# A change to a kernel

A Trainium2 kernel in raw Bass. Each change is traced through the code before it is run; then its result is given, and at the end why.

## The inputs

From the reference program:

~~~python
D_MODEL = 1024
BATCH = 1
SEQ = 512
DEPTH = 2
DEC_BATCH = 1
DEC_SEQ = 256
PAST_LEN = 128
GRID_W = 64
N_BRANCH = 3
BRANCH_WIDTH = D_MODEL // 2
ROPE_THETA = 10000.0
EPS = 1e-6
NEG = -1e30
A_QK_DIM = 64
A_V_DIM = 2 * A_QK_DIM
A_HEADS = BRANCH_WIDTH // A_V_DIM
A_QK_WIDTH = 2 * A_HEADS * A_QK_DIM
Q_BLOCK = 128
B_HEAD_DIM = 64
B_HEADS = BRANCH_WIDTH // B_HEAD_DIM
NA_KH = 8
NA_KW = 16
C_GROUPS = ((128, 1), (512, 4), (2048, 16))
C_HEAD_DIM = 128
C_HEADS_PER_GROUP = BRANCH_WIDTH // C_HEAD_DIM
C_HEADS = len(C_GROUPS) * C_HEADS_PER_GROUP
C_QKV_WIDTH = C_HEADS * C_HEAD_DIM
C_QBLOCK = 64
COL_A_Q = 0
COL_A_K = COL_A_Q + A_QK_WIDTH
COL_A_V = COL_A_K + A_QK_WIDTH
COL_B_Q = COL_A_V + BRANCH_WIDTH
COL_B_K = COL_B_Q + BRANCH_WIDTH
COL_B_V = COL_B_K + BRANCH_WIDTH
COL_C_Q = COL_B_V + BRANCH_WIDTH
COL_C_K = COL_C_Q + C_QKV_WIDTH
COL_C_V = COL_C_K + C_QKV_WIDTH
COL_Z = COL_C_V + C_QKV_WIDTH
COL_G = COL_Z + N_BRANCH * BRANCH_WIDTH
def setup_inputs(seed: int = 0) -> dict:
    key = jax.random.key(seed)
    ks = jax.random.split(key, 22)
    f32 = jnp.float32
    def nrm(k, shape, s):
        return jax.random.normal(k, shape, f32) * s
    def gain(k, shape):
        return 1.0 + 0.02 * jax.random.normal(k, shape, f32)
    return {
        'x_prompt': nrm(ks[0], (BATCH, SEQ, D_MODEL), 1.0),
        'x_sample': nrm(ks[1], (DEC_BATCH, DEC_SEQ, D_MODEL), 1.0),
        'c_prompt': nrm(ks[2], (BATCH, D_MODEL), 1.0),
        'c_sample': nrm(ks[3], (DEC_BATCH, D_MODEL), 1.0),
        'ln_g': gain(ks[4], (DEPTH, D_MODEL)),
        'w_ada': nrm(ks[5], (DEPTH, D_MODEL, 3 * D_MODEL), D_MODEL ** -0.5),
        'b_ada': nrm(ks[6], (DEPTH, 3 * D_MODEL), 0.02),
        'w_in': nrm(ks[7], (DEPTH, D_MODEL, IN_WIDTH), D_MODEL ** -0.5),
        'qn_a': gain(ks[8], (DEPTH, A_QK_DIM)),
        'kn_a': gain(ks[9], (DEPTH, A_QK_DIM)),
        'lam_q1': nrm(ks[10], (DEPTH, A_QK_DIM), 0.1),
        'lam_k1': nrm(ks[11], (DEPTH, A_QK_DIM), 0.1),
        'lam_q2': nrm(ks[12], (DEPTH, A_QK_DIM), 0.1),
        'lam_k2': nrm(ks[13], (DEPTH, A_QK_DIM), 0.1),
        'subln_a': gain(ks[14], (DEPTH, A_V_DIM)),
        'qn_b': gain(ks[15], (DEPTH, B_HEAD_DIM)),
        'kn_b': gain(ks[16], (DEPTH, B_HEAD_DIM)),
        'rpb_b': nrm(ks[17], (DEPTH, B_HEADS, 2 * NA_KH - 1, 2 * NA_KW - 1), 0.1),
        'qn_c': gain(ks[18], (DEPTH, C_HEAD_DIM)),
        'kn_c': gain(ks[19], (DEPTH, C_HEAD_DIM)),
        'w_br': nrm(ks[20], (DEPTH, N_BRANCH, BRANCH_WIDTH, D_MODEL), BRANCH_WIDTH ** -0.5),
        'w_out': nrm(ks[21], (DEPTH, D_MODEL, D_MODEL), D_MODEL ** -0.5),
    }
def setup_inputs(seed=0):
    import zlib
    import numpy as np
    out = dict(_drawn_inputs(seed))
    spreads = {}
    factors = {'ln_g': 6.128,
     'qn_a': 8.0,
     'kn_a': 8.0,
     'lam_q1': 8.0,
     'lam_k1': 8.0,
     'lam_q2': 16.746,
     'lam_k2': 4.44,
     'subln_a': 8.0,
     'qn_b': 8.0,
     'kn_b': 8.0,
     'rpb_b': 8.0,
     'qn_c': 8.0,
     'kn_c': 8.0}
    for name, (base, spread) in spreads.items():
        noise = np.random.default_rng([zlib.crc32(name.encode()), seed]).standard_normal(out[name].shape)
        drawn = base * np.exp(spread * noise) if base else spread * noise
        out[name] = __import__('jax').numpy.asarray(drawn.astype(out[name].dtype))
    for name, factor in factors.items():
        out[name] = (out[name] * factor).astype(out[name].dtype)
    return out
~~~

## The kernel

This version passes the check below. Parts that the changes do not touch are left out, as marked.

~~~python
from contextlib import ExitStack
import math
import numpy as np
import concourse.bass as bass
from concourse import mybir
F32 = mybir.dt.float32
F32R = mybir.dt.float32r
BF16 = mybir.dt.bfloat16
U16 = mybir.dt.uint16
ALU = mybir.AluOpType
ACT = mybir.ActivationFunctionType
AX = mybir.AxisListType
P = 128
D = 1024
DEPTH = 2
SEQ, DEC = 512, 256
TOK = SEQ + DEC
KC = D // P
BW = D // 2
HK = BW // P
TILES = TOK // P
GRID_W = 64
NA_KH, NA_KW = 8, 16
EPS = 1e-6
# ... lines 25 to 30 left out
SEGS = dict(A=4, B=4, C=2)
# ... lines 32 to 45 left out
OUTPUTS = ([(f, half) for f in range(4) for half in range(2)] + [(f, 0) for f in range(4, KC)]
           + [(f, 1) for f in range(4, KC)])
PROMPT_OUT = OUTPUTS.index((KC - 1, 0))
AHEAD = 2
def layer_units(l):
    out, ada = [], [("a", l, e) for e in range(ADA_GROUPS[l])]
    def head(kind, h, g=0, middle=False):
# ... lines 53 to 76 left out
LAYER_UNITS = [layer_units(l) for l in range(DEPTH)]
UNITS = [u for units in LAYER_UNITS for u in units]
# ... lines 79 to 93 left out
        _, l, kind, h, g, t = u
# ... lines 95 to 107 left out
OPENED = [opened(u) for u in UNITS]
ATT = [a for a in OPENED if a is not None]
AT_TILE = {a: n for n, a in enumerate(OPENED)}
ATT_AT = {a: n for n, a in enumerate(ATT)}
assert len(ATT) == len(set(ATT)) == DEPTH * 3 * HEADS * TILES
def turned_events():
    out = []
    for n, u in enumerate(UNITS):
        if n >= 3 and OPENED[n - 3] is not None and OPENED[n - 3][1] == "A":
            out.append(("y", OPENED[n - 3]))
        if n >= 2 and UNITS[n - 2][0] in "qa":
            out.append(("t", UNITS[n - 2]))
# ... lines 120 to 128 left out
FIRST_USE, LAST_USE = {}, {}
for _n, _u in enumerate(UNITS):
    for _p in pieces_of(_u):
        FIRST_USE.setdefault(_p, _n)
        LAST_USE[_p] = _n
PIECES = list(FIRST_USE)
SLOT_OF, BEFORE_IN_SLOT = {}, {}
_held = [None] * RING
for _p in PIECES:
    _b = min(range(RING), key=lambda b: LAST_USE[_held[b]] if _held[b] else -1)
    SLOT_OF[_p], BEFORE_IN_SLOT[_p], _held[_b] = _b, _held[_b], _p
# ... lines 140 to 146 stand in the diff
        if p in BY_NORM:
            continue
# ... lines 149 to 162 stand in the diff
        self.order = list(events)
        self.value = {e: unit * (n + 1) for n, e in enumerate(self.order)}
        self.told = 0
    def at(self, event):
        return self.sem, self.value[event]
    def inc(self, event):
        assert self.order[self.told] == event, (self.order[self.told], event)
        self.told += 1
        return self.sem, self.unit
def build(nc, x_in, c_in, w, w_mod, w_first, rows, cols, ada_first, rpb, ident_in, sum_in, rope_a, rope_c, mask_c, mask_s, mask_b, lam_c, y):
    ctx = ExitStack()
    with ctx:
        place = [16512]
        t_at = {}
        def sb(name, shape, dt=F32, offset=None):
            size = int(np.prod(shape[1:])) * (2 if dt == U16 else 4)
            at = place[0] if offset is None else offset
            t = nc.alloc_sbuf_tensor_at(name, shape, dt, offset=at)
            if offset is None:
                place[0] += -(-size // 32) * 32
            t_at[name] = at
            return t
# ... lines 185 to 187 left out
        w_hi, w_lo, w_raw, w_ada = [], [], [], []
        for b in range(RING):
            w_hi.append(sb(f"w_hi{b}", [P, PIECE], F32R))
            w_lo.append(sb(f"w_lo{b}", [P, PIECE], F32R))
            w_raw.append(sb(f"w_raw{b}", [P, PIECE], F32, t_at[f"w_lo{b}"]))
            w_ada.append(sb(f"w_ada{b}", [P, KC, ADA], F32, t_at[f"w_hi{b}"]))
# ... lines 194 to 212 left out
        bias = [sb(f"bias{b}", [P, 2, 256], F32, slot2 + 4 * (2 * (256 + 160) + 512 * b)) for b in range(4)]
# ... lines 214 to 220 left out
        square = sb("square", [P, 256])
# ... lines 222 to 226 left out
        out_at = ((slot0 + 4 * 2 * TOK, slot2 + 4 * 2 * TOK), (t_at["own_qk"], t_at["probs_t"]),
                  (t_at["square"], slot1 + 4 * 3 * 512))
# ... lines 229 to 234 left out
        cos_a = sb("rope_a_sb", [P, 2, TILES, 32])
        cos_c = sb("rope_c_sb", [P, 2, TILES, 64])
# ... lines 237 to 249 left out
        gain = sb("gain", [P, KC, 2])
        lam = sb("lam", [P, 4])
# ... lines 252 to 260 stand in the diff
        den = sb("den", [P, 4, 2])
        rden = sb("rden", [P, 4, 2])
# ... lines 263 to 272 left out
        ps_tr = pt("ps_tr", 1)
        def sem(name):
# ... lines 275 to 280 stand in the diff
        adas = [u for u in UNITS if u[0] == "a"]
        zs = [u for u in UNITS if u[0] == "z"]
# ... lines 283 to 285 left out
        consts_in = sem("consts_in")
        later_in = sem("later_in")
        ones_set = sem("ones_set")
        silu_step = sem("silu_step")
        c_ready = sem("c_ready")
        x_loaded = [sem(f"x_loaded{k}") for k in range(KC)]
        c_loaded = sem("c_loaded")
        first_small_in = sem("first_small_in")
        lam_c_in = sem("lam_c_in")
        first_in = [sem(f"first_in{k}") for k in range(KC)]
# ... lines 296 to 302 left out
        rel_s_in = tally("rel_s_in", [(l, h) for l in layers for h in range(HEADS)], unit=16 * 4)
        y_kept = [tally(f"y_kept{b}", [(l, p) for l in layers for p in range(b, 2 * KC, 3)], unit=16) for b in range(3)]
# ... lines 305 to 310 stand in the diff
        mod_summed = tally("mod_summed", adas)
        sq_all = tally("sq_all", halves)
# ... lines 313 to 328 left out
        out_lo_ready = tally("out_lo_ready", [(l, k) for l in layers for k in range(KC)])
        proj_ready = tally("proj_ready", UNITS)
# ... lines 331 to 337 stand in the diff
        sin_done = tally("sin_done", roped)
        rope_done = tally("rope_done", roped)
        newton_step = tally("newton_step", [(u, n) for u in items for n in range(3)])
        qk_ready = tally("qk_ready", items)
# ... lines 342 to 364 left out
        part_ready = tally("part_ready", [u for u in UNITS if u[0] == "b" and u[2] != "A"])
        def opens_gates(u):
            return u[0] == "z" and u[3] == 0
        def output_unit(l, p):
            f, half = OUTPUTS[p]
            return ("o", l, 2 * f + half)
        def output_place(u):
            return OUTPUTS.index((u[2] // 2, u[2] % 2))
# ... lines 373 to 389 left out
        def made(u, c0, c1):
            bank = bank_of(u)
            return (ps_proj if bank_key(u)[0] == "proj" else ps_score)[:, bank + c0:bank + c1]
# ... lines 393 to 413 left out
        def near(n):
            first = AT[LAYER_UNITS[UNITS[n][1]][0]]
            back = [n - i if n - i >= first else None for i in range(4)]
            return (*(None if i is None else OPENED[i] for i in back),
                    *(None if i is None else UNITS[i] for i in back[1:]))
        block = ctx.enter_context(nc.Block())
        @block.sync
        def _(sp):
            rel_base = RPB_ALL - (RPB_PAD + 7 * 31 + 15)
            def load_biases(l, h):
# ... lines 424 to 427 left out
                for m in range(2):
                    src = rpb[l, 2 * h + m]
                    for r in range(4):
                        sp.dma_start(rel_p[32 * r:32 * r + 32, m, :],
                                     bass.AP(src.tensor, src.offset + (rel_base + 8 + r - RP),
                                             [[4, 4], [31, 8], [1, RP]])).then_inc(rel_p_in.sem, 16)
                for m in range(2):
                    src = rpb[l, 2 * h + m]
                    for j in range(2):
                        sp.dma_start(rel_s[64 * j:64 * j + 64, m, :],
                                     bass.AP(src.tensor, src.offset + (rel_base + 2 + j - RS),
                                             [[31, 4], [4, 16], [1, RS]])).then_inc(rel_s_in.sem, 16)
            def load_first(k):
                if first_slots[k] in first_slots[:k]:
# ... lines 442 to 453 stand in the diff
                    load_first(1)
                    sp.dma_start(row_lam[:], rows[0, 768:1024].partition_broadcast(P)).then_inc(*lam_in.inc(0))
                    sp.dma_start(row[:], rows[0, 0:768].partition_broadcast(P)).then_inc(*row_in.inc(0))
                    load_first(2)
                if p == PIECES[2]:
                    for k in range(3, KC - 2):
                        load_first(k)
                    for dst, src in ((ident, ident_in), (cos_a, rope_a)):
                        sp.dma_start(dst[:], src).then_inc(consts_in, 16)
                    for k in range(KC - 2, KC):
                        load_first(k)
                if p in PIECES[2:4]:
                    sp.wait_ge(*first_done.at(b - 2))
                if p == PIECES[4]:
# ... lines 468 to 474 left out
                if BEFORE_IN_SLOT[p]:
                    sp.wait_ge(*proj_ready.at(UNITS[LAST_USE[BEFORE_IN_SLOT[p]]]))
                if p[0] == "a":
                    sp.dma_start(w_ada[b][:], w_mod[sum(ADA_GROUPS[:p[1]]) + p[2]]).then_inc(*w_in[b].inc(p))
                else:
                    sp.dma_start(w_raw[b][:, 0:WIDTH[p[0]]], w[STORED[p], :, 0:WIDTH[p[0]]]).then_inc(*w_in[b].inc(p))
# ... lines 481 to 483 left out
        def _(pool):
            pool.memset(ones[:], 1.0).then_inc(ones_set, 1)
            pool.memset(eps[:], EPS).then_inc(ones_set, 1)
# ... lines 487 to 518 left out
        def _(pe):
# ... lines 520 to 526 left out
            def claim(u):
                before = BEFORE_IN_BANK[u]
                if bank_key(u)[0] == "score" and u[1] > 0:
                    pe.wait_ge(*ntop_ready.at((u[1] - 1, "C", HEADS - 1, TILES - 1)))
                elif before is None:
                    return
                elif before[0] in "qzbo":
                    pe.wait_ge(*dve_read.at(before))
                elif before[0] in "ag":
                    pe.wait_ge(*act_read.at(before))
# ... lines 537 to 552 left out
            def joint_tiles(l):
                units = LAYER_UNITS[l][:JOINT]
                slots = [SLOT_OF[p] for p in pieces_of(units[0])]
                def one(u, k):
                    t, b = u[5], slots[k // 4]
                    for n, (s, m) in enumerate(((0, 0), (0, 1), (1, 0))):
                        op = pe.matmul(made(u, 0, 384), (act_hi, act_lo)[s][:, slot_of("A", 0, k), t * P:(t + 1) * P],
                                       (w_hi, w_lo)[m][b][:, k % 4 * 384:(k % 4 + 1) * 384],
# ... lines 561 to 567 stand in the diff
                    claim(u)
                if l == 0:
# ... lines 570 to 573 left out
                for k in range(KC - APART):
# ... lines 575 to 583 left out
                    if l > 0 and k == 2:
                        mean_squares(l, 1)
# ... lines 586 to 594 left out
            def mean_squares(l, half):
                c0, n = COLS[half]
                pe.wait_ge(*sq_added.at((l, last_square(l, half))))
                pe.matmul(ps_pt[:, half * 512:half * 512 + n], ones[:], sq_sum[:, c0:c0 + n], start=True, stop=True
                          ).then_inc(*ms_ready.inc((l, half)))
            def scores(a):
# ... lines 601 to 607 left out
                if ATT_AT[a]:
                    before = ATT[ATT_AT[a] - 1]
                    pe.wait_ge(*(exp_ready if before[1] == "A" else ntop_ready).at(before))
# ... lines 611 to 625 left out
            def turn_probs(a):
                kind, t = a[1], a[3]
                pe.wait_ge(*weight_ready.at(a))
                if ATT_AT[a]:
                    before = ATT[ATT_AT[a] - 1]
                    pe.wait_ge(*pt_act.at(before))
                    if before in pt_dve.value:
                        pe.wait_ge(*pt_dve.at(before))
# ... lines 634 to 636 left out
            def values(a):
# ... lines 638 to 641 left out
                if ATT_AT[a]:
                    before = ATT[ATT_AT[a] - 1]
                    pe.wait_ge(*(y_ready if before[1] == "A" else y_out).at(before))
# ... lines 645 to 663 left out
            def turn_unit(u):
# ... lines 665 to 673 left out
                        op = pe.matmul(ps_tr[:, 2 * s:2 * s + 2], mod_row[:, u[2] % 2, s * P:(s + 1) * P], sums[:],
                                       start=True, stop=True)
# ... lines 676 to 684 stand in the diff
                at = n - AT[LAYER_UNITS[l][0]]
                if joint(u):
# ... lines 687 to 732 left out
                else:
# ... lines 734 to 736 left out
                    b = SLOT_OF[pieces_of(u)[0]]
# ... lines 738 to 740 left out
                    sta = [lambda k, a=a: a[b][:, o + k * P:o + (k + 1) * P] for a in (w_hi, w_lo)]
# ... lines 742 to 757 left out
                if l + 1 < DEPTH and u == output_unit(l, PROMPT_OUT + 1):
                    mean_squares(l + 1, 0)
        @block.scalar
        def _(act):
            def load_params(l):
                act.dma_start(row[:], rows[l, 0:768].partition_broadcast(P)).then_inc(*row_in.inc(l))
                act.dma_start(col[:], cols[l]).then_inc(*col_in.inc(l))
# ... lines 765 to 773 stand in the diff
                if n >= 5:
                    act.wait_ge(*sq_added.at((l, n - 3)))
                dst = sq_sum[:, c0:c0 + m] if n < 2 else sq_new[n % 3][:, 0:m]
                act.activation(dst, merged[:, f, c0:c0 + m], ACT.Square).then_inc(*sq_all.inc((l, n)))
            def lambda_exp(l):
                act.wait_ge(*lam_sums.at(l))
                act.activation(lam[:, 0:2], lam[:, 0:2], ACT.Exp).then_inc(*lam_exp.inc(l))
            def copy_first(k):
# ... lines 782 to 784 left out
                act.activation(first_row[:, k % 2, :], ps_pv[:, k % 2 * 256:k % 2 * 256 + 256],
                               ACT.Copy).then_inc(*first_copied.inc(k))
            def roots(l, half):
                c0, n = COLS[half]
                act.wait_ge(*ms_ready.at((l, half)))
                act.activation(rstd_all[:, c0:c0 + n], ps_pt[:, c0:c0 + n], ACT.Ln,
                               bias=eps[:], scale=1.0 / D).then_inc(*ln_all.inc((l, half)))
                act.wait_ge(*ln_all.at((l, half)))
                act.activation(rstd_all[:, c0:c0 + n], rstd_all[:, c0:c0 + n], ACT.Exp,
                               scale=-0.5).then_inc(*rn_ready.inc((l, half)))
            def normed_high(l, half, k):
                c0, n = COLS[half]
                at = slot_of("A", half, k)
                act.wait_ge(*xn_ready.at((l, half, k)))
                act.activation(act_hi[:, at, c0:c0 + n], normed[:, at, c0:c0 + n], ACT.Identity,
                               bias=mod[:, k, half:half + 1]).then_inc(*hi_ready.inc((l, half, k)))
# ... lines 801 to 820 stand in the diff
                    normed_high(l, half, k)
                    if l == 0 and half == 0 and k + 1 < KC:
                        copy_first(k + 1)
                    if (l, half, k) == (0, 1, 1):
# ... lines 825 to 832 stand in the diff
                    act.wait_ge(*hi_moved.at((l, n - 1)))
                dst, src = move_views(act_hi, yz_hi[:, 0, 0:SEQ], n)
                act.activation(dst, src, ACT.Copy).then_inc(*hi_moved.inc((l, n)))
            def turn_out(u):
                act.wait_ge(*turned_t.at(("t", u)))
                if u[0] == "q":
# ... lines 839 to 843 left out
                    if kind == "B" and t < 4:
# ... lines 845 to 847 left out
                        act.activation(bass.AP(v.tensor, v.offset + first, [v.ap[0], [32, 4], [step, 2], [1, 16]]),
                                       ps_tr[:, 0:P].rearrange("p (r g j) -> p r g j", r=4, g=2), ACT.Copy)
                        act.activation(dst[:, 1, :], ps_tr[:, P:2 * P], ACT.Copy).then_inc(*turned_out.inc(("t", u)))
                        return
                    act.activation(dst, ps_tr[:, 0:256].rearrange("p (a b) -> p a b", a=2),
                                   ACT.Copy).then_inc(*turned_out.inc(("t", u)))
                else:
                    if u[2] >= 2:
                        act.wait_ge(*mod_summed.at((*u[:2], u[2] - 2)))
                    act.activation(mod_new[:, u[2] % 2, :], ps_tr[:, 0:6], ACT.Copy).then_inc(*turned_out.inc(("t", u)))
            def turn_out_y(a):
                l, kind, h, t = a
                act.wait_ge(*turned_t.at(("y", a)))
                act.activation(y_t[:, h, t * P:(t + 1) * P], ps_tr[:, 0:P], ACT.Copy,
                               scale=sub_gain[:]).then_inc(*turned_out.inc(("y", a)))
            def take_y(a):
# ... lines 864 to 874 left out
                act.activation(dst, src, ACT.Copy).then_inc(*y_out.inc(a))
            def take(u):
                bank = bank_of(u)
# ... lines 878 to 884 stand in the diff
                else:
# ... lines 886 to 891 left out
            def rstds(u):
# ... lines 893 to 903 stand in the diff
                act.wait_ge(*pt_ready.at(a))
                if ATT_AT[a]:
                    act.wait_ge(*pv_ready.at(ATT[ATT_AT[a] - 1]))
                act.activation(probs_t[:, 0:n], ps_pt[:, 0:n], ACT.Copy).then_inc(*pt_act.inc(a))
            def exps(a):
# ... lines 909 to 913 left out
                if kind == "C":
                    m = keys + 256
                    op = act.activation(pr[:, 0:m], pr[:, 0:m], ACT.Exp, bias=ntop[:, n % 4, 0:1],
                                        accum_out=den[:, n % 4, 0:1])
                else:
                    for m in range(2):
                        dst = pr[:, 512 * m:512 * m + keys]
                        src = ps_score[:, 512 * m:512 * m + keys] if kind == "A" else dst
                        op = act.activation(dst, src, ACT.Exp, bias=ntop[:, n % 4, m:m + 1],
                                            accum_out=den[:, n % 4, m:m + 1])
                op.then_inc(*exp_ready.inc(a))
            def y_rstds(a):
# ... lines 926 to 928 left out
                act.activation(square[:, 0:P], ps_pv[:, 0:P], ACT.Square, scale=rden[:, n % 4, 0:1],
                               accum_out=y_ss[:, 0:1]).then_inc(*y_sq.inc(a))
                act.wait_ge(*y_sq.at(a))
                act.activation(y_ss[:, 1:2], y_ss[:, 0:1], ACT.Ln, bias=eps[:],
                               scale=1.0 / P).then_inc(*y_ln.inc(a))
                act.wait_ge(*y_ln.at(a))
                act.activation(y_ss[:, 2:3], y_ss[:, 1:2], ACT.Exp, scale=-0.5).then_inc(*y_rstd.inc(a))
# ... lines 936 to 950 left out
            def out_high(l, k):
                if k == 0:
                    act.wait_ge(*pv_ready.at((l, "C", HEADS - 1, TILES - 1)))
# ... lines 954 to 956 left out
                act.activation(out_part(k, 0), merged[:, k, :], ACT.Copy).then_inc(*out_hi_ready.inc((l, k)))
# ... lines 958 to 980 left out
            act.activation(c_silu[:], c_t[:], ACT.Exp, scale=-1.0).then_inc(silu_step, 1)
# ... lines 982 to 984 left out
            for n, u in enumerate(UNITS):
                l = u[1]
                a0, a1, a2, a3, u1, u2, u3 = near(n)
                if u == LAYER_UNITS[l][0]:
# ... lines 989 to 1015 left out
                if u[:1] + u[2:3] == ("b", "C"):
                    for k in range(KC - 1):
                        if u[3] == (2 * k + 4 if k < len(out_early) else 15):
# ... lines 1019 to 1025 stand in the diff
                        move_high(l, i)
                if u1 is not None and u1[0] == "o":
# ... lines 1028 to 1030 left out
                if u == LAYER_UNITS[l][-1]:
# ... lines 1032 to 1035 left out
        def _(dve):
# ... lines 1037 to 1039 left out
            dve.tensor_scalar(c_silu[:], c_silu[:], 1.0, None, ALU.add).then_inc(silu_step, 1)
# ... lines 1041 to 1049 left out
            def prepare_rows(l):
# ... lines 1051 to 1063 left out
                dve.tensor_reduce(lam[:, 0:2], lam_prod[:], AX.X, ALU.add).then_inc(*lam_sums.inc(l))
            def prepare_lambda(l):
# ... lines 1066 to 1076 left out
                dve.tensor_tensor(lam[:, 3:4], lam[:, 2:3], lamrow[:, 0:1], ALU.subtract).then_inc(*lam_ready.inc(l))
# ... lines 1078 to 1083 left out
            def first_gain(k):
# ... lines 1085 to 1088 left out
                dve.tensor_tensor(mod[:, k:k + 9:8, :], ps_tr[:, 4 * k:4 * k + 4].rearrange("p (f g) -> p f g", g=2),
                                  ada_b[:].rearrange("p (f g) -> p f g", g=2)[:, k:k + 9:8, :], ALU.add
# ... lines 1091 to 1094 left out
                dve.scalar_tensor_tensor(out=gain[:, k, :], in0=mod[:, 8 + k, :], scalar=1.0, in1=lng, op0=ALU.add,
                                         op1=ALU.mult).then_inc(*mod_ready.inc((0, k)))
                dve.wait_ge(*mod_ready.at((0, k)))
            def add_squares(l, n):
                half = squared(l, n)[1]
                c0, m = COLS[half]
                dve.wait_ge(*sq_all.at((l, n)))
                same = [i for i in range(2, n) if squared(l, i)[1] == half]
                if same:
                    dve.wait_ge(*sq_added.at((l, same[-1])))
                dve.tensor_tensor(sq_sum[:, c0:c0 + m], sq_sum[:, c0:c0 + m], sq_new[n % 3][:, 0:m], ALU.add
                                  ).then_inc(*sq_added.inc((l, n)))
            def normed_chunk(l, half, k):
                c0, n = COLS[half]
                if k == 0:
                    dve.wait_ge(*rn_ready.at((l, half)))
                dve.scalar_tensor_tensor(out=normed[:, slot_of("A", half, k), c0:c0 + n],
                                         in0=merged[:, k, c0:c0 + n],
                                         scalar=gain[:, k, half:half + 1], in1=rstd_all[:, c0:c0 + n],
                                         op0=ALU.mult, op1=ALU.mult).then_inc(*xn_ready.inc((l, half, k)))
            def normed_low(l, half, k):
                c0, n = COLS[half]
                at = slot_of("A", half, k)
                dve.wait_ge(*hi_ready.at((l, half, k)))
                dve.scalar_tensor_tensor(out=act_lo[:, at, c0:c0 + n], in0=normed[:, at, c0:c0 + n],
                                         scalar=mod[:, k, half:half + 1],
# ... lines 1121 to 1164 stand in the diff
                dve.tensor_tensor(gained[:], made(u, 0, 256), gains, ALU.mult).then_inc(*dve_read.inc(u))
                if kind in ROPE:
                    table, hd = ROPE[kind]
                    cos, sin = (bass.AP(v.tensor, v.offset, [v.ap[0], [0, segs], [0, 2], [1, hd]])
                                for v in (table[:, 0, t, :], table[:, 1, t, :]))
                    v = gained[:]
                    swapped = bass.AP(v.tensor, v.offset + hd, [v.ap[0], [2 * hd, segs], [-hd, 2], [1, hd]])
# ... lines 1172 to 1177 left out
            def item_end(u):
# ... lines 1179 to 1187 stand in the diff
                    tv = turned[:].rearrange("p (s h d) -> p s h d", h=2, d=hd)
                    sv = crossed[:].rearrange("p (s h d) -> p s h d", h=2, d=hd)
                    dve.wait_ge(*sin_done.at(u))
                    dve.tensor_tensor(tv[:, :, 0, :], tv[:, :, 0, :], sv[:, :, 0, :], ALU.subtract)
                dve.wait_ge(*newton_step.at((u, 0)))
                dve.tensor_tensor(y2, y1, y0, ALU.mult).then_inc(*newton_step.inc((u, 1)))
                if kind in ROPE:
                    dve.tensor_tensor(tv[:, :, 1, :], tv[:, :, 1, :], sv[:, :, 1, :], ALU.add
                                      ).then_inc(*rope_done.inc(u))
                dve.wait_ge(*newton_step.at((u, 1)))
                dve.scalar_tensor_tensor(out=y3, in0=y2, scalar=-3.0 * d, in1=y0, op0=ALU.add,
                                         op1=ALU.mult).then_inc(*newton_step.inc((u, 2)))
                src = turned if kind in ROPE else gained
                r = bass.AP(y3.tensor, y3.offset, [y3.ap[0], [1, segs], [0, d]])
                if u != items[0]:
                    dve.wait_ge(*turned_t.at(("t", items[items.index(u) - 1])))
                if kind in ROPE:
                    dve.wait_ge(*rope_done.at(u))
                dve.wait_ge(*newton_step.at((u, 2)))
                dve.tensor_tensor(qk[:].rearrange("p (s d) -> p s d", s=segs),
                                  src[:].rearrange("p (s d) -> p s d", s=segs), r, ALU.mult
                                  ).then_inc(*qk_ready.inc(u))
            def tops(a):
# ... lines 1211 to 1216 left out
                before = UNITS[AT_TILE[a] - 1]
                if before[0] == "b":
                    dve.wait_ge(*(dve_read if before[2] == "A" else part_ready).at(before))
                dve.wait_ge(*score_ready.at(a))
                if kind == "A":
                    dve.tensor_reduce(tp, ps_score[:].rearrange("p (m k) -> p m k", m=2)[:, :, 0:keys], AX.X,
# ... lines 1223 to 1234 left out
                else:
# ... lines 1236 to 1238 left out
                    dve.tensor_tensor_reduce(pr[:, 0:keys], ps_score[:, 0:keys], table[:, w0:w0 + keys], 1.0, LOWEST,
                                             ALU.add, ALU.max, tp[:, 0:1]).then_inc(*masked.inc(a))
# ... lines 1241 to 1250 left out
            def divisors(a):
# ... lines 1252 to 1263 left out
                else:
# ... lines 1265 to 1269 left out
                    dve.scalar_tensor_tensor(out=pr[:, 0:keys], in0=pr[:, 512:512 + keys],
                                             scalar=mix[:, i % 4, 0:1], in1=pr[:, 0:keys], op0=ALU.mult,
                                             op1=ALU.add).then_inc(*weight_ready.inc(a))
# ... lines 1273 to 1285 left out
            def modulate(u):
# ... lines 1287 to 1290 left out
                dve.tensor_tensor(mod[:].rearrange("p f g -> p (f g)")[:, 2 * s0:2 * s0 + n], mod_new[:, e % 2, 0:n],
                                  col[:, COL_ADA + 2 * s0:COL_ADA + 2 * s0 + n], ALU.add).then_inc(*mod_summed.inc(u))
# ... lines 1293 to 1309 left out
            def gated_low(u):
# ... lines 1311 to 1313 left out
                dve.tensor_tensor(yz_lo[:, i // 2, c0:c0 + m], prod[:, i % 2, 0:m],
                                  yz_hi[:, i // 2, c0:c0 + m].bitcast(F32), ALU.subtract).then_inc(*yz_lo_ready.inc(u))
# ... lines 1316 to 1321 left out
            def merge(u):
# ... lines 1323 to 1344 left out
                dve.tensor_tensor(out, out, new, ALU.add).then_inc(*part_ready.inc(u))
            def out_low(l, k):
                dve.wait_ge(*out_hi_ready.at((l, k)))
                dve.tensor_tensor(out_part(k, 1), merged[:, k, :], out_part(k, 0).bitcast(F32),
                                  ALU.subtract).then_inc(*out_lo_ready.inc((l, k)))
            def begin_output(l):
# ... lines 1351 to 1353 left out
                if l + 1 < DEPTH:
# ... lines 1355 to 1360 stand in the diff
                bank = bank_of(u)
# ... lines 1362 to 1366 left out
                dve.scalar_tensor_tensor(out=merged[:, f, c0:c0 + m], in0=ps_proj[:, bank:bank + m],
# ... lines 1368 to 1380 stand in the diff
            for n, u in enumerate(UNITS):
                l = u[1]
                a0, a1, a2, a3, u1, u2, u3 = near(n)
                if u == LAYER_UNITS[l][0]:
# ... lines 1385 to 1409 left out
                if n - 1 in SPLIT_IN:
                    low_part(SPLIT_IN[n - 1])
# ... lines 1412 to 1466 left out
def _strip(m, c0, n=P):
# ... lines 1468 to 1492 left out
    for p, at in STORED.items():
# ... lines 1494 to 1550 left out
~~~

## The check

Each version is built for the chip and then run in the instruction-level simulator with its race detector on. The run must end, and the outputs must be finite and agree with the reference within bounds. A version can fail by a data race, a semaphore race, a deadlock, NaN or inf, wrong values, a read of memory that it has not written, or a refusal by the build. The simulator fills memory that was never written with NaN and refuses most reads of bytes that still belong to an earlier tile.

## Change 1, to the kernel above

~~~diff
--- before.py
+++ after.py
@@ -140,7 +140,7 @@
 WIDTH = dict(q=PIECE, z=D, m=PIECE, o=D, a=2 * PIECE)
 STORED = {p: n for n, p in enumerate(p for p in PIECES if p[0] != "a")}
 FIRST_PIECES = [[p for p in PIECES if p[:4] == ("q", l, "A", 0)] for l in range(DEPTH)]
-BY_NORM = [p for pieces in FIRST_PIECES for p in pieces] + PIECES[2:4]
+BY_NORM = [p for pieces in FIRST_PIECES for p in pieces]
 def split_slots():
     out, before = {}, 0
     for n, p in enumerate(PIECES):
@@ -149,14 +149,14 @@
         if p[0] == "a":
             continue
         free = LAST_USE[BEFORE_IN_SLOT[p]] if BEFORE_IN_SLOT[p] else -1
-        before = max(before + 1, min(free + 3, FIRST_USE[p] - 3))
+        before = max(before + 1, FIRST_USE[p] - 3 if p[:1] + p[2:4] == ("q", "A", 1) else min(free + 3, FIRST_USE[p] - 3))
         assert free < before < FIRST_USE[p] - 1, (p, free, before, FIRST_USE[p])
         out[before] = p
     return out
 SPLIT_IN = split_slots()
-SPLIT_ORDER = PIECES[:4] + [p for n in range(len(UNITS)) for p in
-                           ([SPLIT_IN[n]] if n in SPLIT_IN else
-                            [q for pieces in FIRST_PIECES[1:] for q in pieces if FIRST_USE[q] == n])]
+SPLIT_ORDER = [p for n in range(len(UNITS)) for p in
+               ([SPLIT_IN[n]] if n in SPLIT_IN else
+                [q for pieces in FIRST_PIECES for q in pieces if FIRST_USE[q] == n])]
 class Tally:
     def __init__(self, sem, events, unit=1):
         self.sem, self.unit = sem, unit
@@ -252,9 +252,9 @@
         lam_prod = sb("lam_prod", [P, 2, 64], F32, t_at["probs1"])
         sub_gain = sb("sub_gain", [P, 1])
         eps = sb("eps", [P, 1])
-        ssq = sb("ssq", [P, 4])
+        ssq = sb("ssq", [P, 2, 4])
         rstd_ln = sb("rstd_ln", [P, 4])
-        rstd = sb("rstd", [P, 4])
+        rstd = sb("rstd", [P, 2, 4])
         newton = sb("newton", [P, 3, 4])
         top = sb("top", [P, 4, 2])
         ntop = sb("ntop", [P, 4, 2])
@@ -275,6 +275,12 @@
             return ctx.enter_context(nc.semaphore(name))
         def tally(name, events, unit=1):
             return Tally(sem(name), events, unit)
+        def heads_first(u):
+            return u in LAYER_UNITS[u[1]][:TILES]
+        def roots_of(u):
+            return rstd[:, items.index(u) % 2, 0:SEGS[u[2]]]
+        def squares_of(u):
+            return ssq[:, items.index(u) % 2, 0:SEGS[u[2]]]
         layers = range(DEPTH)
         items = [u for u in UNITS if u[0] == "q"]
         roped = [u for u in items if u[2] != "B"]
@@ -305,6 +311,8 @@
         x_old_in = [tally(f"x_old_in{b}", [(l, p) for l in layers for p in range(b, 2 * KC, 3)], unit=16)
                     for b in range(3)]
         w_in = [tally(f"w_in{b}", [p for p in PIECES if SLOT_OF[p] == b], unit=16) for b in range(RING)]
+        begin_hi_ready = sem("begin_hi_ready")
+        begin_lo_ready = sem("begin_lo_ready")
         w_hi_ready = tally("w_hi_ready", SPLIT_ORDER)
         w_lo_ready = tally("w_lo_ready", SPLIT_ORDER)
         mod_raw = tally("mod_raw", adas)
@@ -331,7 +339,7 @@
         act_read = tally("act_read", [u for u in UNITS if u[0] in "qazg"])
         dve_read = tally("dve_read", [u for u in UNITS if u[0] in "qzbo"])
         sq_ready = tally("sq_ready", items)
-        ssq_ready = tally("ssq_ready", items)
+        ssq_ready = tally("ssq_ready", [u for u in items if not heads_first(u)])
         ln_ready = tally("ln_ready", items)
         rstd_ready = tally("rstd_ready", items)
         cos_done = tally("cos_done", roped)
@@ -442,12 +450,11 @@
                     sp.wait_ge(*first_done.at(first_slots.index(first_slots[k])))
                 sp.dma_start(first_ada[k][:], w_first[k]).then_inc(first_in[k], 16)
             for k in range(KC):
-                if k == KC - 1:
-                    load_first(0)
                 sp.dma_start(merged[:, k, :], x_in[:, k, :]).then_inc(x_loaded[k], 16)
             for dst, src in ((ada_b, ada_first), (sums, sum_in)):
                 sp.dma_start(dst[:], src).then_inc(first_small_in, 16)
             sp.dma_start(col[:], cols[0]).then_inc(*col_in.inc(0))
+            load_first(0)
             for p in PIECES:
                 b = SLOT_OF[p]
                 if p == PIECES[1]:
@@ -561,7 +568,9 @@
                                        start=(k == 0 and n == 0), stop=(k == KC - 1 and n == 2))
                     return op
                 def ready(k):
-                    if k % 4 == 0:
+                    if (l, k) == (0, 0):
+                        pe.wait_ge(begin_lo_ready, 1)
+                    elif k == 4 or k == (1 if l == 0 else 0):
                         pe.wait_ge(*w_lo_ready.at(pieces_of(units[0])[k // 4]))
                     pe.wait_ge(*lo_ready.at((l, 0, k)))
                 for u in units:
@@ -676,9 +685,9 @@
                 op.then_inc(*turned_t.inc(("t", u)))
             pe.wait_ge(ones_set, 3)
             pe.wait_ge(c_ready, 1)
+            mean_squares(0, 0)
             first_columns(0)
-            for half in range(2):
-                mean_squares(0, half)
+            mean_squares(0, 1)
             for n, u in enumerate(UNITS):
                 l = u[1]
                 a0, a1, a2, a3, u1, u2, u3 = near(n)
@@ -765,9 +774,12 @@
             def load_lam(l):
                 act.dma_start(row_lam[:], rows[l, 768:1024].partition_broadcast(P)).then_inc(*lam_in.inc(l))
             def high_part(p):
-                b, n = SLOT_OF[p], WIDTH[p[0]]
+                b, n, c0 = SLOT_OF[p], WIDTH[p[0]], 0
                 act.wait_ge(*w_in[b].at(p))
-                act.activation(w_hi[b][:, 0:n], w_raw[b][:, 0:n], ACT.Copy).then_inc(*w_hi_ready.inc(p))
+                if p == PIECES[0]:
+                    c0 = 384
+                    act.activation(w_hi[b][:, 0:c0], w_raw[b][:, 0:c0], ACT.Copy).then_inc(begin_hi_ready, 1)
+                act.activation(w_hi[b][:, c0:n], w_raw[b][:, c0:n], ACT.Copy).then_inc(*w_hi_ready.inc(p))
             def squares(l, n):
                 f, half = squared(l, n)
                 c0, m = COLS[half]
@@ -801,20 +813,19 @@
             def norm_beside_outputs(l, p):
                 if p == PROMPT_OUT + 2:
                     roots(l + 1, 0)
+                    normed_high(l + 1, 0, 0)
                 if p == PROMPT_OUT + 3:
                     high_part(FIRST_PIECES[l + 1][0])
-                if p == PROMPT_OUT + 4:
-                    normed_high(l + 1, 0, 0)
+                    normed_high(l + 1, 0, 1)
             def norm(l):
                 if l == 0:
+                    roots(l, 0)
                     copy_first(0)
                     high_part(PIECES[0])
-                    for half in range(2):
-                        roots(l, half)
                 for half, k in normed_in_order(l):
-                    if l > 0 and (half, k) == (0, 0):
+                    if l > 0 and half == 0 and k < AHEAD:
                         continue
-                    if l > 0 and (half, k) == (0, AHEAD + 2):
+                    if (half, k) == (0, AHEAD + 2) if l > 0 else (half, k) == (1, 0):
                         roots(l, 1)
                     if l > 0 and (half, k) == (0, AHEAD + 1):
                         high_part(FIRST_PIECES[l][1])
@@ -825,8 +836,8 @@
                         high_part(PIECES[1])
                     if (l, half, k) == (0, 1, 4):
                         lambda_exp(0)
-                    if l == 0 and half == 1 and k in (4, 5):
-                        high_part(PIECES[k - 2])
+                    if l == 0 and half == 1 and k in (5, 6):
+                        high_part(PIECES[k - 3])
             def move_high(l, n):
                 act.wait_ge(*proj_ready.at(("q", l, "B", 3, 0, 3)))
                 if n > 0:
@@ -878,7 +889,17 @@
                 act.wait_ge(*proj_ready.at(u))
                 if u[0] == "q":
                     _, _, kind, h, g, t = u
-                    act.activation(square[:], made(u, 0, 256), ACT.Square).then_inc(*sq_ready.inc(u))
+                    if heads_first(u):
+                        segs = SEGS[kind]
+                        d = 256 // segs
+                        if items.index(u) >= 2:
+                            act.wait_ge(*newton_step.at((items[items.index(u) - 2], 2)))
+                        for s in range(segs):
+                            op = act.activation(square[:, s * d:(s + 1) * d], made(u, s * d, (s + 1) * d), ACT.Square,
+                                                accum_out=squares_of(u)[:, s:s + 1])
+                        op.then_inc(*sq_ready.inc(u))
+                    else:
+                        act.activation(square[:], made(u, 0, 256), ACT.Square).then_inc(*sq_ready.inc(u))
                     act.activation(tile_of(kind, h, g, 2, t), made(u, 256, 384), ACT.Copy).then_inc(*act_read.inc(u))
                 elif u[0] == "a":
                     act.activation(mod_row[:, u[2] % 2, :], ps_proj[:, bank:bank + ADA], ACT.Copy).then_inc(*act_read.inc(u))
@@ -893,11 +914,11 @@
                 kind = u[2]
                 segs = SEGS[kind]
                 d = 256 // segs
-                act.wait_ge(*ssq_ready.at(u))
-                act.activation(rstd_ln[:, 0:segs], ssq[:, 0:segs], ACT.Ln, bias=eps[:],
+                act.wait_ge(*(sq_ready if heads_first(u) else ssq_ready).at(u))
+                act.activation(rstd_ln[:, 0:segs], squares_of(u), ACT.Ln, bias=eps[:],
                                scale=1.0 / d).then_inc(*ln_ready.inc(u))
                 act.wait_ge(*ln_ready.at(u))
-                act.activation(rstd[:, 0:segs], rstd_ln[:, 0:segs], ACT.Exp,
+                act.activation(roots_of(u), rstd_ln[:, 0:segs], ACT.Exp,
                                scale=-0.5).then_inc(*rstd_ready.inc(u))
             def copy_probs(a):
                 n = min(512, len(blocks(a[1], a[3])) * P)
@@ -1019,7 +1040,7 @@
                             out_high(l, k)
                 if u1 is not None and u1[0] == "b" and u[0] == "o":
                     begin_output(l)
-                if n in SPLIT_IN:
+                if n in SPLIT_IN and SPLIT_IN[n] not in PIECES[2:4]:
                     high_part(SPLIT_IN[n])
                 if u[2:4] == ("B", 3) and u[0] == "q" and u[5] > 3:
                     for i in range(0, 5) if u[5] == 4 else range(5, KC + 1):
@@ -1121,44 +1142,49 @@
                                          in1=act_hi[:, at, c0:c0 + n].bitcast(F32), op0=ALU.add,
                                          op1=ALU.subtract).then_inc(*lo_ready.inc((l, half, k)))
             def norm_beside_outputs(l, p):
-                if p == PROMPT_OUT + 3:
+                if p == PROMPT_OUT + 2:
                     dve.wait_ge(*mod_ready.at((l + 1, 0)))
                     normed_chunk(l + 1, 0, 0)
+                if p == PROMPT_OUT + 3:
+                    normed_low(l + 1, 0, 0)
+                    normed_chunk(l + 1, 0, 1)
                 if p == PROMPT_OUT + 4:
                     low_part(FIRST_PIECES[l + 1][0])
-                    normed_chunk(l + 1, 0, 1)
+                    normed_low(l + 1, 0, 1)
             def norm(l):
                 if l == 0:
-                    low_part(PIECES[0])
+                    begin_low_part()
                 order = normed_in_order(l)
                 for n, (half, k) in enumerate(order):
                     if l == 0 and half == 0:
                         first_gain(k)
                     if l == 0 or n >= AHEAD:
                         normed_chunk(l, half, k)
-                    if n:
+                    if n > (AHEAD if l > 0 else 1):
                         normed_low(l, *order[n - 1])
+                    if l == 0 and n == 0:
+                        normed_low(l, half, k)
+                        low_part(PIECES[0])
+                    if l > 0 and (half, k) == (0, AHEAD + 1):
+                        finish_squares(l - 1)
                     if (l, half, k) == (0, 1, 1):
                         prepare_rows(0)
                     if (l, half, k) == (0, 1, 2):
                         low_part(PIECES[1])
                     if (l, half, k) == (0, 1, 4):
                         prepare_lambda(0)
-                    if (l, half, k) == (0, 1, 5):
-                        low_part(PIECES[2])
                     if l > 0 and (half, k) == (0, AHEAD + 1):
                         low_part(FIRST_PIECES[l][1])
                 normed_low(l, *order[-1])
-                if l == 0:
-                    low_part(PIECES[3])
             def item_begin(u):
                 _, _, kind, h, g, t = u
                 bank = bank_of(u)
                 segs = SEGS[kind]
                 gains = row[:, ROW_GAIN[kind]:ROW_GAIN[kind] + 256]
-                dve.wait_ge(*sq_ready.at(u))
-                dve.tensor_reduce(ssq[:, 0:segs], square[:].rearrange("p (s d) -> p s d", s=segs), AX.X,
-                                  ALU.add).then_inc(*ssq_ready.inc(u))
+                if not heads_first(u):
+                    dve.wait_ge(*sq_ready.at(u))
+                    dve.tensor_reduce(squares_of(u), square[:].rearrange("p (s d) -> p s d", s=segs), AX.X,
+                                      ALU.add).then_inc(*ssq_ready.inc(u))
                 dve.wait_ge(*act_read.at(u))
                 if u != items[0]:
                     dve.wait_ge(*qk_ready.at(items[items.index(u) - 1]))
@@ -1179,9 +1205,9 @@
                 _, _, kind, h, g, t = u
                 segs = SEGS[kind]
                 d = 256 // segs
-                y0, y1, y2, y3 = (rstd[:, 0:segs], newton[:, 0, 0:segs], newton[:, 1, 0:segs], newton[:, 2, 0:segs])
+                y0, y1, y2, y3 = (roots_of(u), newton[:, 0, 0:segs], newton[:, 1, 0:segs], newton[:, 2, 0:segs])
                 dve.wait_ge(*rstd_ready.at(u))
-                dve.scalar_tensor_tensor(out=y1, in0=ssq[:, 0:segs], scalar=d * EPS, in1=y0, op0=ALU.add,
+                dve.scalar_tensor_tensor(out=y1, in0=squares_of(u), scalar=d * EPS, in1=y0, op0=ALU.add,
                                          op1=ALU.mult).then_inc(*newton_step.inc((u, 0)))
                 if kind in ROPE:
                     hd = ROPE[kind][1]
@@ -1355,6 +1381,10 @@
                     prepare(l + 1)
                     scale_gain(l + 1)
             added = [2] * DEPTH
+            def finish_squares(l):
+                while added[l] < len(OUTPUTS):
+                    add_squares(l + 1, added[l])
+                    added[l] += 1
             def finish_output(u):
                 l, p = u[1], output_place(u)
                 f, half = OUTPUTS[p]
@@ -1368,13 +1398,19 @@
                                          scalar=mod[:, 16 + f, half:half + 1], in1=x_old[p % 3][:, 0:m],
                                          op0=ALU.mult, op1=ALU.add).then_inc(*dve_read.inc(u))
                 if l + 1 < DEPTH:
-                    while added[l] + 2 <= p or (p in (PROMPT_OUT, len(OUTPUTS) - 1) and added[l] <= p):
+                    while added[l] + 2 <= p or (p == PROMPT_OUT and added[l] <= p):
                         add_squares(l + 1, added[l])
                         added[l] += 1
+            def begin_low_part():
+                b, n = SLOT_OF[PIECES[0]], 384
+                dve.wait_ge(begin_hi_ready, 1)
+                dve.tensor_tensor(w_lo[b][:, 0:n], w_raw[b][:, 0:n], w_hi[b][:, 0:n].bitcast(F32),
+                                  ALU.subtract).then_inc(begin_lo_ready, 1)
             def low_part(p):
                 b, n = SLOT_OF[p], WIDTH[p[0]]
+                c0 = 384 if p == PIECES[0] else 0
                 dve.wait_ge(*w_hi_ready.at(p))
-                dve.tensor_tensor(w_lo[b][:, 0:n], w_raw[b][:, 0:n], w_hi[b][:, 0:n].bitcast(F32),
+                dve.tensor_tensor(w_lo[b][:, c0:n], w_raw[b][:, c0:n], w_hi[b][:, c0:n].bitcast(F32),
                                   ALU.subtract).then_inc(*w_lo_ready.inc(p))
             for n in range(2, 16):
                 add_squares(0, n)
~~~

### Trace

1. Hunks in order.
 - `BY_NORM`, `split_slots`, `SPLIT_ORDER`: `PIECES[2:4]` become ordinary split pieces; A head 1 pieces split at `FIRST_USE - 3`.
 - `ssq`, `rstd`: [P,4] becomes [P,2,4], with helpers `heads_first`, `roots_of`, `squares_of`.
 - New semaphores `begin_hi_ready`, `begin_lo_ready`; `ssq_ready` loses the first `TILES` units of each layer.
 - Sync: `load_first(0)` moves behind x, the small inputs and `col`.
 - PE: `ready(k)` uses the begin semaphore; `mean_squares(0, 0)` goes before `first_columns(0)`.
 - ACT: `high_part` of piece 0 is split at column 384; `roots(0, 0)` and normed highs of layer 1 move earlier, `roots(0, 1)` later; pieces 2 and 3 move to k = 5, 6; `take` squares with `accum_out`; `rstds` takes its operands by parity.
 - DVE: norm, lows, `finish_squares`, `begin_low_part`, `item_begin` and `item_end` follow suit.

2. Space. `sb` rounds to 32 bytes. `ssq` was 16 bytes padded to 32 and is now exactly 32; `rstd` likewise. No later address moves.

3. Split order. Does each tally still see its events in order? `before` starts at 0 and is at least 1 for the first split piece, so n = 0 is not in `SPLIT_IN` and `SPLIT_ORDER` begins with `PIECES[0]`, `PIECES[1]`. `PIECES[2]` and `PIECES[3]` follow, since `before` strictly increases. If their first use is unit 6, they get 3 and 4; the assert asks 4 < 5. ACT issues them inside norm at (1,5) and (1,6) and skips them in the loop by `not in PIECES[2:4]`. DVE issues `low_part` at n = 4 and 5 by `n - 1 in SPLIT_IN`. The increments match the tally on both engines. For layer 1, the head 1 pieces move later, beyond the layer's first unit, so `FIRST_PIECES[1]` keeps its place.

4. Piece 0 in two parts. ACT writes `w_hi[:, 0:384]`, increments `begin_hi_ready`, then does 384:n with `w_hi_ready`. DVE `begin_low_part` overwrites `w_lo[:, 0:384]`, which aliases `w_raw`. Can that destroy what ACT still reads? ACT's second copy reads only `w_raw[:, c0:n]` with c0 = 384, which is disjoint. PE at (0,0) waits `begin_lo_ready` 1 and reads columns 0:384; at k = 1 it waits `w_lo_ready` of piece 0; at k = 4, of piece 1. Layer 1 waits at k = 0 and 4. Every column is covered, and the high part is implied because DVE waited for it.

5. Start-up cycle? DVE first runs `add_squares(0, n)` for 2..15, freeing PE's `mean_squares(0, 0)`. ACT `roots(0,0)` waits `ms_ready`, then does `copy_first(0)` and both parts of piece 0. `first_columns(0)` needs the DMA, which now comes later but before the weight loop. DVE waits `begin_hi_ready`, then `first_gain(0)`, chunk 0, `normed_low(0,0,0)` (needs `hi_ready`, issued by ACT right after the high part), `low_part(PIECES[0])`. PE's `mean_squares(0,1)` needs only squares DVE issued before norm. No edge returns to its source on the printed lines. `roots(0,1)` is issued before `normed_high(0,1,0)`, and DVE's half 1 chunk waits `rn_ready`. The two halves lie in ps_pt columns 0:512 and 512:768, separate banks, so PE writing one while ACT reads the other does not collide.
 `eps` in the earlier roots: `ms_ready` comes from PE after `wait_ge(ones_set, 3)`, which covers the memset.

6. Low counts. Layer 0: n = 0 does low 0; n = 1 does none since `n > 1` fails; n = 2 does low 1; the tail does the last. Layer 1: lows 0 and 1 come at PROMPT_OUT+3 and +4; n = 3 does low 2. Chunks 0 and 1 are at +2 and +3; n ≥ 2 does the rest. ACT does highs 0 and 1 at +2 and +3 and skips k < 2. Each happens once, in order.

7. Outputs beside layer 1. PROMPT_OUT = 11, the last p is 15. ACT at 13: `roots(1,0)`, then a wait on chunk 0. PE's `mean_squares(1,0)` follows unit 12 and needs square 11 or earlier, added at p = 11. DVE at 13 waits `rn_ready`, then writes chunk 0. DVE's adds: 12 at p = 14, 13 at p = 15, then 14 and 15 in `finish_squares(0)` at (0,3). ACT's square 15 waits `sq_added` 12, met at p = 14. PE at k == 2 of layer 1 waits square 15; DVE reaches it after low 2, needing nothing from a later PE step. ACT reaches `roots(1,1)` only at (0,4). No cycle.
 Early writes of `act_hi`, `act_lo` and `normed`, and later reads of `sq_new`, could meet an alias; the lines placing those buffers and `out_part` are left out, so this stays open.

8. Squares by accumulation. A: SEGS 4, d = 64, four Square ACTIVATEs into `ssq[:, idx%2, s]`. The Trainium skill states that an ACTIVATE can give an accumulator output along the free dimension. ScalarE may read PSUM. The last op increments `sq_ready`; the ScalarE queue is strict FIFO, and `exps` uses the same shape of two accumulating calls under one increment.
 Does ACT overwrite `ssq` or `rstd` too soon? Unit u waits `newton_step(u-2, 2)`; that third DVE step follows the waits on steps 0 and 1, so the `ssq` read and all `y0` reads are finished. Unit 6 returns to `ssq_ready`: DVE reduces into slot 0 after `item_end(5)`, and `item_end(4)` had waited `rstd_ready(4)`, so the Ln read is over.
 `rstds` for heads-first waits `sq_ready`, not the dropped `ssq_ready`. DVE's `gained` still waits `act_read`, so the two engines do not share the bank.

9. Scratch `square`. Nothing reads it for these units. Does ACT overwrite an earlier DVE read? The last non-heads item's `rstds` waited `ssq_ready`, so the reduce is done. In layer 1 the region had also served as an output part; `take` waits `proj_ready` of a later unit, behind PE's output matmuls. `rstd_ln` is written and read by ACT alone, RAW closed by `ln_ready`.

10. Can the new wait stall? `take(u)` needs `item_end(u-2)`, which needs `rstds(u-2)` and `turned_t(u-3)`, both of earlier units; the loop lines are left out, but the software lag of one or two units shown by `near` makes a cycle unlikely.

11. No fault follows from the printed lines. The riskiest new access is ACT's accumulation into `squares_of(u)`, closed by `act.wait_ge(*newton_step.at((items[items.index(u) - 2], 2)))`; the unprinted aliases behind the earlier layer 1 norm remain the residual risk. The forecast is a pass.

Verdict before the run: it passes the check (chance of passing: 77 in 100).

### Result

The version passed the check. It also gave the right result on a Trainium2 chip.

## Why change 1 passed

A near version failed with a data race:

~~~text
RaceCondition: Single-core race (core 0)
WRITE(rstd_141) without proper synchronization with prior op READ(rstd_141) which is DVE instruction #85, but this WRITE is only synchronized with DVE instructions through #78.
Prior Instruction I-21696 : DVE TensorTensor wait:S[newton_step]>=1 out=[dt.float32@newton_142_set+4:[[12, 128], [1, 4]]] in=[dt.float32@newton_142_set:[[12, 128], [1, 4]], dt.float32@rstd_141_set:[[4, 128], [1, 4]]] op=AluOpType.mult  update:S[newton_step]++1
[cut]
~~~

From that version to this one:

~~~diff
--- before.py
+++ after.py
@@ -255,5 +255,5 @@
         ssq = sb("ssq", [P, 2, 4])
         rstd_ln = sb("rstd_ln", [P, 4])
-        rstd = sb("rstd", [P, 4])
+        rstd = sb("rstd", [P, 2, 4])
         newton = sb("newton", [P, 3, 4])
         top = sb("top", [P, 4, 2])
@@ -278,4 +278,6 @@
         def heads_first(u):
             return u in LAYER_UNITS[u[1]][:TILES]
+        def roots_of(u):
+            return rstd[:, items.index(u) % 2, 0:SEGS[u[2]]]
         def squares_of(u):
             return ssq[:, items.index(u) % 2, 0:SEGS[u[2]]]
@@ -892,5 +894,5 @@
                         d = 256 // segs
                         if items.index(u) >= 2:
-                            act.wait_ge(*newton_step.at((items[items.index(u) - 2], 0)))
+                            act.wait_ge(*newton_step.at((items[items.index(u) - 2], 2)))
                         for s in range(segs):
                             op = act.activation(square[:, s * d:(s + 1) * d], made(u, s * d, (s + 1) * d), ACT.Square,
@@ -917,5 +919,5 @@
                                scale=1.0 / d).then_inc(*ln_ready.inc(u))
                 act.wait_ge(*ln_ready.at(u))
-                act.activation(rstd[:, 0:segs], rstd_ln[:, 0:segs], ACT.Exp,
+                act.activation(roots_of(u), rstd_ln[:, 0:segs], ACT.Exp,
                                scale=-0.5).then_inc(*rstd_ready.inc(u))
             def copy_probs(a):
@@ -1204,5 +1206,5 @@
                 segs = SEGS[kind]
                 d = 256 // segs
-                y0, y1, y2, y3 = (rstd[:, 0:segs], newton[:, 0, 0:segs], newton[:, 1, 0:segs], newton[:, 2, 0:segs])
+                y0, y1, y2, y3 = (roots_of(u), newton[:, 0, 0:segs], newton[:, 1, 0:segs], newton[:, 2, 0:segs])
                 dve.wait_ge(*rstd_ready.at(u))
                 dve.scalar_tensor_tensor(out=y1, in0=squares_of(u), scalar=d * EPS, in1=y0, op0=ALU.add,
~~~

Dropping `ssq_ready` for the first six units of each layer removes an ordering that protected more than the squares. In the kernel before the change, `rstds` waited on `ssq_ready`. DVE raised it in `item_begin(u)`, which it issues after `item_end(u-1)`, so ACT's Exp could not overwrite `rstd` while the previous unit's Newton steps read it. With `sq_ready`, raised by ACT itself, that order is gone.

The near version kept a single `rstd`. Its message names a DVE TensorTensor waiting `newton_step` >= 1 and reading `rstd`: `y2 = y1 * y0` of `items[0]`. The write is likely the Exp for `items[1]`; its instruction is cut. No wait in `take` covers that pair, because `items.index(u) >= 2` is false there; only the second slot of `roots_of` separates them.

From `items[2]` on, a slot is reused. `act.wait_ge(*newton_step.at((items[items.index(u) - 2], 2)))` precedes the Exp on ACT, and step 2 is the last reader of `y0`. By itself, the near version's wait with index 0 does not cover the reads of steps 1 and 2. Two slots with index 0 were not run. From the seventh item of each layer, `ssq_ready` orders again. The rule, that a write must be ordered after the last read of its bytes, comes from the message.

The trace in hindsight. The forecast was right. Step 8 decided it: it checked the overwrite of both `ssq` and `rstd`, two units back, against Newton step 2.

Step 10 is false where it says "`take(u)` needs `item_end(u-2)`, which needs" also "`turned_t(u-3)`". `take` waits only for `newton_step` 2 of that unit, which `item_end` issues before its wait on `turned_t`; through `item_end(u-3)` the latest such wait needed is `turned_t(u-4)`.

Steps 7 and 10 left aliases and loop order open on left-out lines; the simulator pass settles both for the simulator, and the correct chip run shows no harm there.

To carry over. When a cross-engine wait is dropped because its value is now produced on the waiting engine, list every buffer that wait also protected from overwriting. For each, check that slot count and replacement wait reach the last read, not the first, including the first trips that skip the wait.
